# A change to a kernel

A Trainium2 kernel in Tile. Each change is traced through the code before it is run; then its result is given, and at the end why.

## The inputs

From the reference program:

~~~python
D_MODEL = 1024
BATCH = 1
SEQ = 1024
DEPTH = 1
ATT_HEADS = 8
ATT_KV_HEADS = 2
ATT_HEAD_DIM = 64
ATT_GROUP = ATT_HEADS // ATT_KV_HEADS
WINDOW = 128
ATT_BLOCK = 128
RET_HEADS = 4
RET_KEY_DIM = 128
RET_VAL_DIM = 256
RET_CHUNK = 128
D_FF = -(-8 * D_MODEL // (3 * 256)) * 256
EPS = 1e-6
ATT_Q_W = ATT_HEADS * ATT_HEAD_DIM
ATT_KV_W = ATT_KV_HEADS * ATT_HEAD_DIM
RET_QK_W = RET_HEADS * RET_KEY_DIM
RET_V_W = RET_HEADS * RET_VAL_DIM
IN_WIDTHS = (ATT_Q_W, ATT_KV_W, ATT_KV_W, RET_QK_W, RET_QK_W, RET_V_W, RET_V_W, D_MODEL, D_MODEL)
D_IN = sum(IN_WIDTHS)
HEAD_DIM = 64
D_MIX = D_MODEL
D_ATTN = D_MIX // 2
D_SGU = D_MIX - D_ATTN
N_ATTN_HEADS = D_ATTN // HEAD_DIM
N_SGU_GROUPS = D_SGU // HEAD_DIM
SGU_GROUP_DIM = D_SGU // N_SGU_GROUPS
D_IN_PROJ = 3 * D_ATTN + 2 * D_SGU
DILATED_BRANCHES = ((128, 1), (512, 4), (2048, 16))
SGU_CHUNK = 128
D_FF_2 = 4 * D_MODEL
N_REL_BUCKETS = 32
REL_MAX_DISTANCE = 1024
RMS_EPS = 1e-6
LN_EPS = 1e-5
NEG_INF = -1e30
def setup_inputs(seed=0):
    out = dict(first_inputs(seed))
    for name, value in second_inputs(seed + 1).items():
        if name != "x":
            out[name + "_2"] = value
    return out
def setup_inputs(seed=0):
    import zlib
    import numpy as np
    out = dict(_drawn_inputs(seed))
    spreads = {}
    factors = {'norm_mix': 2.763,
     'att_sinks': 28.688,
     'ret_gn_gain': 6.773,
     'norm_ffn': 3.451,
     'sgu_ln_b_2': 5.431}
    for name, (base, spread) in spreads.items():
        noise = np.random.default_rng([zlib.crc32(name.encode()), seed]).standard_normal(out[name].shape)
        drawn = base * np.exp(spread * noise) if base else spread * noise
        out[name] = __import__('jax').numpy.asarray(drawn.astype(out[name].dtype))
    for name, factor in factors.items():
        out[name] = (out[name] * factor).astype(out[name].dtype)
    return out
~~~

## The kernel

This version passes the check below. Parts that the changes do not touch are left out, as marked.

~~~python
from collections import deque
from contextlib import ExitStack
import numpy as np
import concourse.bass as bass
import concourse.tile as tile
from concourse import mybir
from concourse._compat import with_exitstack
F32 = mybir.dt.float32
F32R = mybir.dt.float32r
AF = mybir.ActivationFunctionType
ALU = mybir.AluOpType
PSUM = bass.MemoryType.PSUM
DRAM = bass.MemoryType.DRAM
P = 128
D = 1024
SEQ = 1024
NT = SEQ // P
DFF = 2816
DFF2 = 4096
EPS = 1e-6
LN_EPS = 1e-5
BIG = 3.0e38
# ... lines 23 to 30 stand in the diff
L_BIAS = L_CLS + L_BAND
def _constants():
    c = {}
    ident = np.eye(P, dtype=np.float32)
    j = np.arange(P)[:, None].astype(np.float64)
    i = np.arange(P)[None, :].astype(np.float64)
    dect, dq = [], []
    for h in range(4):
        lg = RET_LOG_G[h]
        dect.append(np.where(i >= j, np.exp(-lg * (j + 1.0)), 0.0) * 128.0 ** -0.5)
# ... lines 41 to 48 left out
    c["c_alibi"] = np.concatenate(
        [np.where(ok, -8.0 * slopes[h] * dist, -8.0e30) for h in range(8)], axis=1
    ).astype(np.float32)
    def bucket(rel):
# ... lines 53 to 56 left out
        return np.where(rel > 0, 16, 0) + np.where(n < 8, n, large)
# ... lines 58 to 73 left out
class Act:
    def __init__(self, k, name, nkt):
        self.k, self.name, self.nkt = k, name, nkt
        self.t = {}
        self.missing = set()
    def expect(self, tiles):
        self.missing |= set(tiles)
    def ensure(self, tiles):
        while self.missing & set(tiles):
            self.k.pump()
    def pair(self, kp, half):
        if (kp, half) not in self.t:
            self.t[(kp, half)] = (
                self.k.S(f"{self.name}h{kp}_{half}", [P, 2, 512], F32R),
                self.k.S(f"{self.name}l{kp}_{half}", [P, 2, 512], F32R),
            )
        return self.t[(kp, half)]
    def half(self, kt, half):
        self.ensure(range(4 * half, 4 * half + 4))
        h, l = self.t[(kt // 2, half)]
        return h[:, kt % 2, :], l[:, kt % 2, :]
    def tok(self, kt, t):
        self.ensure([t])
# ... lines 97 to 105 stand in the diff
        self.tc, self.nc, self.a = tc, tc.nc, a
        self.cp = ctx.enter_context(tc.tile_pool(name="cp", bufs=1))
        self.sp = ctx.enter_context(tc.tile_pool(name="sp", bufs=self.NS))
        self.rp = ctx.enter_context(tc.tile_pool(name="rp", bufs=2))
        self.hp = ctx.enter_context(tc.tile_pool(name="hp", bufs=6))
        self.mp = ctx.enter_context(tc.tile_pool(name="mp", bufs=24))
        self.pm = ctx.enter_context(tc.tile_pool(name="pm", bufs=4, space=PSUM))
        self.pt = ctx.enter_context(tc.tile_pool(name="pt", bufs=3, space=PSUM))
        self.pv = ctx.enter_context(tc.tile_pool(name="pv", bufs=1, space=PSUM))
        self.dp = ctx.enter_context(tc.tile_pool(name="dp", bufs=1, space=DRAM))
        self.n = 0
        self.pend, self.act = deque(), []
        self.chunks, self.pieces = [], []
        self.raw, self.raw_next, self.raw_live = {}, 0, 0
        self.n_split, self.n_used = 0, 0
        self.ready = {}
        self.ahead = 1
        self.mid_pump = True
        self.oldest, self.most = False, 99
        self.late, self.open = [], set()
        self.new = 1
        self.low = self.nc.vector
    def nm(self, s):
        self.n += 1
        return f"{s}_{self.n}"
    def S(self, name, shape=(P, 1024), dt=F32):
        return self.sp.tile(list(shape), dt, tag="s", name=self.nm(name))
    def H(self, name, shape=(P, 512), dt=F32):
        return self.hp.tile(list(shape), dt, tag="h", name=self.nm(name))
    def M(self, name, n):
        return self.mp.tile([P, 8], F32, tag="m", name=self.nm(name))[:, :n]
    def PM(self, name):
        return self.pm.tile([P, 512], F32, tag="mm", name=self.nm(name))
    def PS(self, name):
        return self.PM(name)
    def PT(self, name):
        return self.pt.tile([P, 4, P], F32, tag="tp", name=self.nm(name))
    def PV(self, name):
        return self.pv.tile([P, 512], F32, tag="pv", name=self.nm(name))
    def pump(self, new=None):
        old = list(self.act)
        if self.oldest:
            for g in old:
                self._step(g)
            old = []
        for _ in range(self.new if new is None else new):
            if not self.pend or len(self.act) >= self.most:
                break
            g = self.pend.popleft()
            self.act.append(g)
            self._step(g)
        for g in reversed(old):
            self._step(g)
# ... lines 159 to 169 left out
    def add_piece(self, key, ck, shape, src):
        def emit(r):
            hi = self.S("wh", shape, F32R)
            lo = self.S("wl", shape, F32R)
# ... lines 174 to 180 left out
    def split(self, hi, lo, s, late=False):
        self.nc.scalar.copy(hi, s)
        def rest():
            e.tensor_tensor(lo, s, hi.bitcast(F32), ALU.subtract)
        e = self.low
        if late:
            self.late.append(rest)
        else:
            rest()
    def flush(self, n=None):
        n = len(self.late) if n is None else n
        ops, self.late = self.late[:n], self.late[n:]
        for op in ops:
            op()
# ... lines 195 to 197 left out
            r = self.rp.tile([P, 2048], F32, tag="raw", name=self.nm("raw"))
# ... lines 199 to 203 left out
    def split_next(self):
        key, ck, emit = self.pieces[self.n_split]
# ... lines 206 to 219 left out
    def tick(self):
        n = len(self.late)
        for _ in range(2):
            if self.n_split < len(self.pieces) and self.n_split - self.n_used < self.ahead:
                self.split_next()
        self.flush(n)
    def get(self, key):
        while key not in self.ready:
            self.flush()
            self.split_next()
        if key in self.open:
            self.flush()
        self.n_used += 1
        return self.ready.pop(key)
# ... lines 234 to 239 left out
        for u, key in enumerate(keys):
# ... lines 241 to 243 left out
    def t2_chunk(self, wa, ca, wb, cb, keys):
        def load(s):
            return lambda r: r.rearrange("p (k s c) -> p k s c", k=8, s=2)[:, :, s, :]
        va = wa[:, ca : ca + P].rearrange("(k p) c -> p k c", p=P)
        vb = wb[:, cb : cb + P].rearrange("(k p) c -> p k c", p=P)
        ck = self.add_chunk([(load(0), va), (load(1), vb)])
        for u, key in enumerate(keys):
# ... lines 251 to 256 left out
        for u, key in enumerate(keys):
# ... lines 258 to 260 left out
    def s_chunks(self, specs):
# ... lines 262 to 280 left out
        for i in range(len(specs)):
            for n in ((2, 5, 1, 3, 6) if i == 0 else (1, 3, 6)):
                put(i, n)
            nxt = i + 1 < len(specs)
            if nxt:
                put(i + 1, 2)
            if nxt:
# ... lines 288 to 293 left out
    def s_emits(self, view, form):
# ... lines 295 to 298 left out
        def fin(src):
            t = self.S("ws", [P, 2, 4, P], F32R)
            self.split(form(t[:, 0]), form(t[:, 1]), src, late=True)
            return t[:, 0], t[:, 1]
        def comb(key, f):
            def e(r):
                tmp[key] = t = form(self.H("tc", [P, 4, P]))
# ... lines 306 to 308 left out
        sub = lambda o, x, y: nc.vector.tensor_tensor(o, x, y, ALU.subtract)
# ... lines 310 to 315 left out
            7: comb("t3", lambda r, t: sub(t, blk(r, 1, 1), blk(r, 0, 1))),
            4: comb("t4", lambda r, t: sub(t, blk(r, 1, 0), tmp["t2"])),
        }
    def d_chunks(self, w, k0, m, key, order):
        nc = self.nc
        view = lambda r: r[:, : 512 * m].rearrange("p (k c) -> p k c", k=m)
        apart = order.index(2) < order.index(6)
# ... lines 323 to 328 stand in the diff
        def piece(p, j):
            ks = slice(2 * j, min(2 * j + 2, m))
            n = ks.stop - ks.start
            def blk(kh, ch):
                if ck[kh, ch] not in self.raw:
                    self.flush()
                    self.load_raw(ck[kh, ch])
                return view(self.raw[ck[kh, ch]])[:, ks, :]
            def t1():
                tmp[j] = self.S("wt", [P, n, 512])
                sub(tmp[j], blk(0, 1), blk(0, 0))
            def emit(r):
                if apart and p == order[0] and j == 0:
                    for i in range(nj):
# ... lines 343 to 349 stand in the diff
                elif p == 3:
                    sub(blk(0, 1), blk(1, 1), blk(0, 1))
                src = (tmp[j] if p in (5, 6) or p == 4 and not apart else own[j] if p == 4 or p == 2 and apart
                       else view(r)[:, ks, :])
                hi = self.S("wh", [P, n, 512], F32R)
                lo = self.S("wl", [P, n, 512], F32R)
                self.split(hi, lo, src, late=True)
                if apart and p == 6:
                    def t4(t=tmp.pop(j)):
                        sub(own[j], own[j], t)
                    self.late.append(t4)
                elif not apart and p == 1:
                    t1()
                elif not apart and p == 2:
                    sub(tmp[j], src, tmp[j])
                if p == 4:
                    (own if apart else tmp).pop(j)
                return hi, lo
            self.add_emit(f"{key}:{p}_{j}", ck[at[p]] if p in at else None, emit)
        for p in order:
            for j in range(nj):
                piece(p, j)
    def upgrade(self, X, S):
        nc = self.nc
        add = lambda o, x, y: nc.vector.tensor_tensor(o, x, y, ALU.add)
        sub = lambda o, x, y: nc.vector.tensor_tensor(o, x, y, ALU.subtract)
        while X.missing:
            yield
        late = []
        def put(i, kp, t):
            hi, lo = self.S(f"S{i}h", [P, 2, 512], F32R), self.S(f"S{i}l", [P, 2, 512], F32R)
            nc.scalar.copy(hi, t)
            S.t[(i, kp)] = (hi, lo)
            late.append((lo, t, hi.bitcast(F32)))
        def rest():
            sub(*late.pop(0))
# ... lines 386 to 416 left out
        S.ready = True
    def s_group(self, ps, w, ops, first):
        nc = self.nc
        hi, lo = w
        for i, (xh, xl) in enumerate(ops):
# ... lines 422 to 424 left out
    def s_run(self, X, S, pairs, at={}):
# ... lines 426 to 428 left out
        A = lambda kh, th: [X.half(4 * kh + i, th) for i in range(4)]
# ... lines 430 to 494 left out
    def t_group(self, ps, w, X, half, kts, cs=0):
        nc = self.nc
        hi, lo = w
        n = len(kts)
        for i, kt in enumerate(kts):
            xh, xl = X.half(kt, half)
            wh, wl = hi[:, kt, cs : cs + P], lo[:, kt, cs : cs + P]
# ... lines 502 to 506 left out
    def t_unit(self, w, X, evac, kts=range(8)):
        for half in range(2):
# ... lines 509 to 513 left out
    def m_group(self, ps, X, t, ws, mid=None):
        nc = self.nc
        n = len(ws)
        for i, (kt, wh, wl) in enumerate(ws):
            xh, xl = X.tok(kt, t)
            nc.tensor.matmul(ps, xh, wh, start=(i == 0), stop=False)
            nc.tensor.matmul(ps, xh, wl, start=False, stop=False)
            nc.tensor.matmul(ps, xl, wh, start=False, stop=(i == n - 1))
            if n == 8 and i == 3 and self.mid_pump:
                self.pump()
                if mid is not None:
                    mid()
# ... lines 526 to 539 left out
    def to_feat(self, xn, X, t):
        X.missing.discard(t)
        self._to_feat(xn, X, t)
    def _to_feat(self, xn, X, t):
        nc = self.nc
        for q in range(2):
            tp = self.PT("tp")
            for s in range(4):
                kt = 4 * q + s
# ... lines 549 to 558 left out
    def norm_chain(self, xt, t, g_bc, X):
        nc = self.nc
        xn = self.S("xn")
        ssq = self.M("ssq", 1)
        nc.scalar.activation(xn, xt, AF.Square, accum_out=ssq)
        r = yield from self.rstd(ssq, 1, 1.0 / D, EPS)
        nc.vector.scalar_tensor_tensor(xn, xt, r, g_bc, op0=ALU.mult, op1=ALU.mult)
# ... lines 566 to 571 left out
    def plan(self):
        a = self.a
        w_in = a["w_in"][0]
        def m_full(w, c0, key):
            for c in range(2):
                self.m_chunk(w, 4 * c, 4, c0, 512, [f"{key}_{2 * c}", f"{key}_{2 * c + 1}"])
        for c in range(2):
            m_full(w_in, O_RV + 512 * c, f"rv{c}")
# ... lines 580 to 586 left out
        for c in range(2):
# ... lines 588 to 592 left out
            for u in range(2):
                def src(hi, lo, r, u=u):
                    return hi, lo, r.rearrange("p (k c) -> p k c", k=4)[:, :, u * 256 : u * 256 + 256]
                self.add_piece(f"ao{2 * c + u}", ck, [P, 4, 256], src)
        self.d_chunks(a["w_ret_o"][0], 0, 4, "ro", ORD_R)
        self.d_chunks(a["w_out"][0], 0, 4, "wo", ORD_O)
# ... lines 599 to 604 left out
        self.s_chunks(specs)
        self.dchunks = [(0, 3), (6, 4), (14, 4)]
        for k0, m in self.dchunks:
            self.d_chunks(a["w_down"][0], k0, m, f"d{k0}", ORD_D)
        w2 = a["w_in_2"][0]
        m_full(w2, 1024, "v")
        m_full(w2, 2048, "zv")
# ... lines 612 to 619 stand in the diff
        self.s_chunks(specs)
        self.echunks = [(8 * c, 4) for c in range(4)]
        for k0, m in self.echunks:
            self.d_chunks(a["w_ff2_2"][0], k0, m, f"e{k0}", ORD_E)
    def run(self):
        nc, a = self.nc, self.a
        self.plan()
        dp = self.dp
# ... lines 628 to 631 left out
        X = Act(self, "X", 8)
        X.expect(range(NT))
        xin = a["x"][0]
        g_mix = None
        for t in range(NT):
            xt = self.S("xt")
            nc.sync.dma_start(xt, xin[t * P : (t + 1) * P, :])
            if t == 0:
                g_mix = self.bcast("gmix", a["norm_mix"][0])
            self.pend.append(self.norm_chain(xt, t, g_mix, X))
# ... lines 642 to 644 left out
        for step in "100s01s010ss":
            if step == "s":
                self.split_next()
                self.flush()
            else:
                self.pump(int(step))
        rv_d = dp.tile([SEQ, 1024], F32, name="rv_d")
        for c in range(2):
            ws = [self.get(f"rv{c}_{s}") for s in range(4)]
            wl = [(kt, ws[kt // 2][0][:, kt % 2, :], ws[kt // 2][1][:, kt % 2, :]) for kt in range(8)]
            for t in range(NT):
                if c == 1 and t >= 7:
                    self.ahead = 3
# ... lines 658 to 662 left out
                vt = self.H("vt")
# ... lines 664 to 684 left out
        tp = self.PT("tp")
        nc.tensor.transpose(tp[:, 0, 0:8], self.gnr, self.ident[0:8, 0:8])
        nc.vector.tensor_scalar(self.gn2, tp[:, 0, 0:8], 0.5, None, op0=ALU.mult)
    def block1(self, X, XS):
        nc, a, dp = self.nc, self.a, self.dp
# ... lines 690 to 741 left out
        self.ahead = 4
# ... lines 743 to 747 left out
        self.ahead = 1
# ... lines 749 to 765 left out
        self.ret_chunks, self.ret_heads, rows = 32, 4, {}
# ... lines 767 to 787 left out
        self.mid_rows = rows
# ... lines 789 to 791 left out
        self.a_ok = lambda k0, p: self.ret_heads <= (2 if p == 1 else 0) if k0 == 0 else left[0] <= {1: 12, 2: 8}.get(p, 0)
# ... lines 793 to 799 left out
        for i in range(8):
# ... lines 801 to 803 left out
            for half in range(2):
                sl = slice(512 * half, 512 * half + 512)
# ... lines 806 to 819 left out
        self.ahead = WR
# ... lines 821 to 823 left out
        def gate_load():
            if finals:
                i, th = finals.popleft()
                t, sl = self.S("gm", [P, 2, 512]), slice(512 * th, 512 * th + 512)
# ... lines 828 to 830 left out
        def ro_evac(p, s, ps):
            th, ch = self.OUT[p]
# ... lines 833 to 852 left out
        for t in range(NT):
            xt = self.S("xt")
            nc.sync.dma_start(xt, xin[t * P : (t + 1) * P, :])
            res.append(xt)
        def wo_evac(p, s, ps):
            th, ch = self.OUT[p]
            t = 4 * th + s
            sl = res[t][:, 512 * ch : 512 * ch + 512]
# ... lines 861 to 864 left out
        self.ahead = WO
        self.d_run("wo", 8, 4, ORD_O, wo_evac)
        self.ffn1(X2, x1_d)
    def ffn1(self, X, x1_d):
        nc, a, dp = self.nc, self.a, self.dp
# ... lines 870 to 887 left out
        self.ahead = 3
        S = Act(self, "S", 0)
        self.pend.append(self.upgrade(X, S))
        for half in range(2):
# ... lines 892 to 897 left out
        def gate_ev(i):
            def ev(th, c, ps, add):
                t = self.S("sg", [P, 2, 512]) if (i + c, 1 - th) not in sg else sg[i + c, 1 - th][1]
                sl = t[:, th, :]
# ... lines 902 to 908 left out
        def up_ev(i):
            def ev(th, c, ps, add):
                sl, t = sg[i + c, th]
# ... lines 912 to 925 left out
        self.ahead = 3
# ... lines 927 to 935 left out
        x2_d = [dp.tile([P, 1024], F32, name=f"x2_d{t}") for t in range(NT)]
# ... lines 937 to 939 left out
        self.ahead, self.a_ahead = WD, AD
# ... lines 941 to 943 left out
        xn = {}
        def turn(t):
            while t not in xn:
                self.pump()
            self.to_feat(xn.pop(t), Z, t)
        for ci, (k0, m) in enumerate(self.dchunks):
# ... lines 950 to 953 left out
            def evac(p, s, ps):
                th, ch = self.OUT[p]
                t = 4 * th + s
                sl = res[t][:, 512 * ch : 512 * ch + 512]
                nc.vector.tensor_tensor(sl, ps, sl, ALU.add)
                if last:
                    if p == 6:
                        self.a_ahead = AL
                    if p in (2, 4):
                        self.pend.append(self.final_chain(res[t], t, gf, gm, x2_d[t], xn))
                    if p == 4 and s > 1:
                        turn(s - 2)
                elif p in (7, 4):
                    self.a_load()
            self.d_run(f"d{k0}", k0, m, ORD_D, evac)
        v_d = dp.tile([SEQ, 512], F32, name="v_d")
        self.oldest, self.most = True, 2
        self.ahead = 1
# ... lines 972 to 978 left out
        self.oldest, self.most = False, 99
        self.block2(Z, x2_d, v_d)
    def v_group(self, Z, t, wl, v_d, mid):
        nc = self.nc
        ps = self.PM("v")
        self.m_group(ps, Z, t, wl, mid)
        self.tick()
        vt = self.H("vt")
# ... lines 987 to 991 left out
    OUT = {1: (0, 0), 5: (1, 1), 6: (0, 1), 3: (0, 1), 7: (1, 1), 2: (0, 0), 4: (1, 0)}
    def d_queue(self, mid_d, chunks, orders):
        self.mid_d, self.mid_rows, self.a_ready = mid_d, {}, {}
        self.a_todo = deque((k0, m, p, j) for (k0, m), o in zip(chunks, orders) for p in o for j in range((m + 1) // 2))
        self.a_rows = deque(k0 + (i + m * (o[0] == 2)) % (2 * m) for (k0, m), o in zip(chunks, orders) for i in range(2 * m))
        self.a_tmp, self.a_done, self.a_used, self.a_ahead = {}, 0, 0, AR
        self.a_ok = lambda k0, p: True
    def a_load(self, n=1):
        for _ in range(n):
# ... lines 1001 to 1004 left out
    def a_split(self, force=False, s=0):
        if not self.a_todo:
            return
        nc = self.nc
        k0, m, p, j = self.a_todo[0]
        if not force and self.a_done - self.a_used >= self.a_ahead - s % 2 * 2:
            return
        need = [k0 + b + i for b in ((0,) if p in (1, 6, 7) else (m,) if p in (2, 4) else (0, m))
                for i in range(2 * j, min(2 * j + 2, m))]
        while not self.a_ok(k0, p) or any(i not in self.mid_rows for i in need):
            if not force:
                return
            self.pump()
        self.a_todo.popleft()
        self.a_done += 1
        n = min(2, m - 2 * j)
        hi, lo = self.S("midh", [P, n, 512], F32R), self.S("midl", [P, n, 512], F32R)
        if p == 5:
            self.a_tmp[j] = self.S("mt", [P, n, 512])
        for i in range(n):
            r0, r1 = self.mid_rows.get(k0 + 2 * j + i), self.mid_rows.get(k0 + m + 2 * j + i)
            (a11, a21), (a12, a22) = ((r[:, 0:512], r[:, 512:1024]) if r is not None else (None, None) for r in (r0, r1))
            t = self.a_tmp[j][:, i, :] if p in (5, 6, 3) else None
            e = nc.vector if p in S_DVE and self.mid_d is None else nc.gpsimd
            if p == 5:
                e.tensor_tensor(t, a21, a22, ALU.add)
            elif p == 6:
                e.tensor_tensor(t, t, a11, ALU.subtract)
            elif p == 3:
                e.tensor_tensor(t, a12, t, ALU.subtract)
            elif p == 7:
                e.tensor_tensor(a21, a11, a21, ALU.subtract)
            self.split(hi[:, i, :], lo[:, i, :], {1: a11, 7: a21, 2: a12, 4: a22}.get(p, t), late=True)
            if p == 7:
                del self.mid_rows[k0 + 2 * j + i]
            if p == 4:
                del self.mid_rows[k0 + m + 2 * j + i]
        if p == 3:
            del self.a_tmp[j]
        self.a_ready[k0, p, j] = hi, lo
    def d_first(self):
        m = self.a_todo[0][1]
        self.a_load(m)
        for _ in range((m + 1) // 2):
            yield
            yield
# ... lines 1051 to 1089 stand in the diff
        ssq = self.M("ssq", 1)
        nc.scalar.activation(xn, xt, AF.Square, accum_out=ssq)
        r = yield from self.rstd(ssq, 1, 1.0 / D, EPS)
        nc.vector.scalar_tensor_tensor(xt, xt, r, gf, op0=ALU.mult, op1=ALU.mult)
        nc.sync.dma_start(x2_d, xt)
        yield
        ssq = self.M("ssq", 1)
        nc.scalar.activation(xn, xt, AF.Square, accum_out=ssq)
        r = yield from self.rstd(ssq, 1, 1.0 / D, EPS)
        nc.vector.scalar_tensor_tensor(xn, xt, r, gm, op0=ALU.mult, op1=ALU.mult)
        done[t] = xn
    def query_operand(self):
        nc = self.nc
        q = {}
        def put(h, ps):
            q[h] = t = self.S("qst", [P, 2, 512], F32R)
            for s in range(2):
                pr = slice(64 * s, 64 * s + 64)
                nc.scalar.copy(t[pr, s, :], ps[pr, :])
            for s in range(2):
                pr, po = slice(64 * s, 64 * s + 64), slice(64 - 64 * s, 128 - 64 * s)
                nc.vector.tensor_tensor(t[po, s, :], ps[pr, :], t[pr, s, :].bitcast(F32), ALU.subtract)
        return q, put
    def key_operand(self):
        nc = self.nc
        k = [self.S("kst", dt=F32R) for _ in range(3)]
        def put(h, ps):
            sl = slice(512 * h, 512 * h + 512)
            for s in range(2):
                pr = slice(64 * s, 64 * s + 64)
                nc.scalar.copy(k[s][pr, sl], ps[pr, :])
            for s in range(2):
                pr, po = slice(64 * s, 64 * s + 64), slice(64 - 64 * s, 128 - 64 * s)
                nc.vector.tensor_tensor(k[2][pr, sl], ps[pr, :], k[s][pr, sl].bitcast(F32), ALU.subtract)
                nc.scalar.copy(k[s][po, sl], ps[pr, :])
        return k, put
    def score(self, ps, q, k, s, q0, k0, step, nk):
# ... lines 1127 to 1132 left out
        nc.tensor.matmul(ps, t[pr, s, qc], k[2][pr, kc], start=False, stop=True, skip_group_check=True)
    def att1_quad(self, n, u, aq, ak, av, att):
# ... lines 1135 to 1137 left out
        k0 = max(0, (n - 1) * P)
# ... lines 1139 to 1145 left out
        for s in range(2):
            for j in range(2):
# ... lines 1148 to 1151 left out
                nc.scalar.activation(z[:, x, :nk], z[:, x, :nk], AF.Exp, bias=nm[:, x : x + 1], scale=-1.0,
                                     accum_out=den[:, x : x + 1])
# ... lines 1154 to 1179 left out
        at = self.H("at", [P, 2, 2, 64])
# ... lines 1181 to 1184 left out
        tp = self.PM("tq").rearrange("p (a b) -> p a b", b=P)
        for j in range(2):
            nc.tensor.transpose(tp[:, j, :], at[:, j].rearrange("p s d -> p (s d)"), self.ident)
        hi, lo = att.pair(u, n // 4)
# ... lines 1189 to 1196 left out
    def retention(self, h, qd, kT, rg_d, rows):
# ... lines 1198 to 1229 left out
                nc.tensor.matmul(po, qd[:, cs], st["S"], start=False, stop=True)
# ... lines 1231 to 1236 left out
                    nc.vector.scalar_tensor_tensor(new, st["S"], gc, kv, op0=ALU.mult, op1=ALU.add)
# ... lines 1238 to 1244 left out
        def finish():
# ... lines 1246 to 1257 left out
            for half in range(2):
                for f in range(2):
# ... lines 1260 to 1262 left out
                    sl = slice(512 * half, 512 * half + 512)
# ... lines 1264 to 1269 left out
    def bias_build(self):
        nc, a, dp = self.nc, self.a, self.dp
# ... lines 1272 to 1278 left out
        for lo, hi in ((0, L_CLS), (L_CLS, L_BIAS)):
# ... lines 1280 to 1287 left out
    def bias_load(self, off, n, name, heads=range(8)):
        d2 = self.bias_d
        per = 1024 // n
        tiles = []
# ... lines 1292 to 1299 left out
    def block2(self, Z, x2_d, v_d):
        nc, a, dp = self.nc, self.a, self.dp
        self.ahead = 2
        pieces = self.pieces8
        zv = [self.S("zv", [P, 2, 512]) for _ in range(4)]
        mv = self.mp.tile([P, 8, 2], F32, tag="mv", name="lnmv", bufs=4)
        wl = pieces("zv")
# ... lines 1307 to 1331 left out
        sgu_d = [dp.tile([P, 1024], F32, name=f"sgu_d{i}") for i in range(4)]
        for t in range(NT):
            self.pend.append(self.sgu_tile(t, zv, mv, r, ln, wsT, bT, mix_d))
        self.ahead = 1
        qs, ks = [], []
# ... lines 1337 to 1340 left out
        for i in range(4):
            mx = self.S("mix")
            nc.sync.dma_start(mx, mix_d[i])
            def gate(h, ps):
                g = self.H("g")
                nc.scalar.activation(g, ps, AF.Gelu_apprx_tanh)
                nc.vector.tensor_tensor(g, g, mx[:, 512 * h : 512 * h + 512], ALU.mult)
                nc.sync.dma_start(sgu_d[i][:, 512 * h : 512 * h + 512], g)
            self.t_unit(self.get(f"zu{i}"), Z, gate)
# ... lines 1350 to 1355 left out
        cls_d = dp.tile([SEQ, 2, 264], F32, name="cls_d")
        cls = [self.dil_quad("c", (c, qb), u, qs, ks, vc, cb, cls_d)
               for u in range(2) for qb in range(2) for c in range(4)]
        for i in range(2):
            k, put = self.key_operand()
            ks.append(k)
            self.t_unit(self.get(f"k{i}"), Z, put)
        w = [self.get(f"k{i}") for i in (2, 3)]
        self.ahead = 0
        puts = []
        for i in range(2):
            k, put = self.key_operand()
            ks.append(k)
            puts.append(put)
        for half in range(2):
            if half == 1:
                vc_load(0)
                cb += self.bias_load(0, 384, "cb", range(4))
                self.pend.extend(cls)
            for i in range(2):
                ps = self.PM("mm")
                self.t_group(ps, w[i], Z, half, range(8))
                puts[i](half, ps)
                if half == 1 and i == 0:
                    for c in range(1, 4):
                        vc_load(c)
# ... lines 1382 to 1390 stand in the diff
            nc.sync.dma_start(vb[m // 2][0 : hi - lo, m % 2, :], v_d[lo:hi, :])
# ... lines 1392 to 1462 stand in the diff
        nc.vector.tensor_tensor(ssq, sq[:, t, 0:1], sq[:, t, 1:2], ALU.add)
        r = yield from self.rstd(ssq, 1, 1.0 / D, EPS)
        nc.vector.scalar_tensor_tensor(y, y, r, gpo, op0=ALU.mult, op1=ALU.mult)
        nc.vector.tensor_tensor(xt, xt, y, ALU.add)
        nc.sync.dma_start(x3_d, xt)
        yield
        ssq = self.M("ssq", 1)
        nc.scalar.activation(y, xt, AF.Square, accum_out=ssq)
        r = yield from self.rstd(ssq, 1, 1.0 / D, EPS)
        nc.vector.scalar_tensor_tensor(y, xt, r, gpf, op0=ALU.mult, op1=ALU.mult)
        done[t] = y
    def ffn2(self, X, x3_d, turns):
        nc, a, dp = self.nc, self.a, self.dp
        mid_d = [dp.tile([P, 1024], F32, name=f"mid2_d{i}") for i in range(DFF2 // P)]
        def relu2(i, th, ps, add):
            f = self.H("f")
            src = ps
            if add is not None:
# ... lines 1481 to 1483 left out
            nc.scalar.activation(f, f, AF.Square)
            nc.sync.dma_start(mid_d[i][:, 512 * th : 512 * th + 512], f)
        self.ahead = 2
        S = Act(self, "S", 0)
        self.pend.append(self.upgrade(X, S))
        w = {}
        for half in range(2):
            for i in range(4):
                if half == 0:
                    w[i] = self.get(f"f{i}")
                ps = self.PM("f")
                self.t_group(ps, w[i], X, half, range(8))
                self.tick()
                relu2(i, half, ps, None)
                self.pump()
# ... lines 1499 to 1502 left out
        self.ahead = 3
# ... lines 1504 to 1508 left out
        self.ahead, self.a_ahead = WE, AE
        X.t.clear()
        S.t.clear()
        ys = [self.S("y2") for _ in range(NT)]
        for ci, (k0, m) in enumerate(self.echunks):
            last = ci == len(self.echunks) - 1
            if last:
                gpo = self.bcast("gpo2", a["g_post_ffn_2"][0])
            sq, yg, xs = {}, {}, {}
            def evac(p, s, ps):
                th, ch = self.OUT[p]
                t = 4 * th + s
                sl = ys[t][:, 512 * ch : 512 * ch + 512]
                if ci == 0 and p in (ORD_E[0], 5, 6, 4):
                    nc.scalar.copy(sl, ps)
                else:
                    nc.vector.tensor_tensor(sl, ps, sl, ALU.add)
                if p in (7, 4) and not last:
                    self.a_load()
                if last and p == 6:
                    self.a_ahead = AL
                if last and p in (3, 7):
                    xs[t] = self.S("x3")
                    nc.sync.dma_start(xs[t], x3_d[t])
                    sq[t] = q = self.M("osq", 2)
                    nc.scalar.activation(self.H("junk"), sl, AF.Square, accum_out=q[:, 0:1])
                    nc.gpsimd.tensor_scalar(q[:, 0:1], q[:, 0:1], 1.0 / D, EPS, op0=ALU.mult, op1=ALU.add)
                    yg[t] = self.S("yg")
                    nc.gpsimd.tensor_tensor(yg[t][:, 512 * ch : 512 * ch + 512], sl, gpo[:, 512 * ch : 512 * ch + 512], ALU.mult)
                if last and p in (2, 4):
                    nc.scalar.activation(self.H("junk"), sl, AF.Square, accum_out=sq[t][:, 1:2])
                    nc.vector.tensor_tensor(yg[t][:, 512 * ch : 512 * ch + 512], sl, gpo[:, 512 * ch : 512 * ch + 512], ALU.mult)
                    self.pend.append(self.out_chain(yg.pop(t), xs.pop(t), t, sq[t]))
            self.d_run(f"e{k0}", k0, m, ORD_E, evac)
        self.drain()
    def out_chain(self, yg, xt, t, sq):
        nc = self.nc
        r = yield from self.rstd(sq[:, 1:2], 1, 1.0 / D, sq[:, 0:1])
        for ch in range(2):
            sl = slice(512 * ch, 512 * ch + 512)
            if ch == 1 and t < 6:
                nc.scalar.activation(yg[:, sl], yg[:, sl], AF.Copy, scale=r)
                nc.gpsimd.tensor_tensor(yg[:, sl], yg[:, sl], xt[:, sl], ALU.add)
            else:
                nc.vector.scalar_tensor_tensor(yg[:, sl], yg[:, sl], r, xt[:, sl], op0=ALU.mult, op1=ALU.add)
            nc.sync.dma_start(self.a["out"][0][t * P : (t + 1) * P, sl], yg[:, sl])
    def sgu_tile(self, t, zv, mv, r, ln, wsT, bT, mix_d):
        nc = self.nc
        z = zv[t // 2][:, t % 2, :]
        nc.vector.tensor_scalar(z, z, mv[:, t, 0:1], r[:, t : t + 1], op0=ALU.subtract, op1=ALU.mult)
        nc.gpsimd.tensor_tensor(z, z, ln[:, 0, :], ALU.mult)
        nc.gpsimd.tensor_tensor(z, z, ln[:, 1, :], ALU.add)
        yield
        yield
        ps = self.PM("sgu").rearrange("p (k t) -> p k t", k=4)
        for g in range(8):
            pr = slice(64 * (g % 2), 64 * (g % 2) + 64)
            nc.tensor.matmul(ps[pr, g // 2, :], z[:, 64 * g : 64 * g + 64], wsT[:, g, :], start=True, stop=True)
# ... lines 1567 to 1588 stand in the diff
            q0, k0, step, nk, b0 = c + 512 * qb, c, 4, 256, 128 - 128 * qb
            segs = [(0, P, vt[c][:, 0, :]), (P, P, vt[c][:, 1, :])]
            co = self.H("co", [P, 264])
        else:
            n = where
            lo, hi = max(0, P * n - 64), min(SEQ, P * n + 192)
            q0, k0, step, nk, b0 = n * P, lo, 1, hi - lo, lo - (P * n - 64)
            segs = []
            for m in (n, n + 1):
                a0, a1 = max(0, P * m - 64), min(SEQ, P * m + 64)
                segs.append((a0 - lo, a1 - a0, vt[m // 2][0 : a1 - a0, m % 2, :]))
            x2 = self.S("xc", [P, 2, 264])
            nc.sync.dma_start(x2[:, 0, :], cls_d[n * P : n * P + P, u, :])
            co = x2[:, 1, :]
        sc = [self.PS("sc") for _ in range(2)]
        for j in range(2):
            for s in range(2):
                self.score(sc[s][:, 256 * j : 256 * j + nk], qs[2 * u + j], ks[2 * u + j], s, q0, k0, step, nk)
        z = self.S("z", [P, 4, 256])
        for s in range(2):
            for j in range(2):
                h, x = 4 * u + 2 * j + s, 2 * j + s
                nmc = co[:, 256 + x : 257 + x]
                nc.vector.tensor_tensor_reduce(
                    out=z[:, x, :nk], in0=sc[s][:, 256 * j : 256 * j + nk], in1=bias[h][:, b0 : b0 + nk], scale=-0.125,
                    scalar=BIG, op0=ALU.add, op1=ALU.min, accum_out=nmc)
                nc.scalar.activation(z[:, x, :nk], z[:, x, :nk], AF.Exp, bias=nmc, scale=-1.0,
                                     accum_out=co[:, 260 + x : 261 + x])
        yield
        pT = self.S("pT", [P, 8, P])
        for g in range(2):
            tp = self.PT("tp")
            for x in range(2):
                for e, (o, w, _) in enumerate(segs):
                    nc.tensor.transpose(tp[0:w, 2 * x + e, :], z[:, 2 * g + x, o : o + w], self.ident)
            if kind == "c" or segs[0][1] == segs[1][1]:
                if g == 0:
                    nc.scalar.copy(pT[:, 0:4, :], tp)
                else:
                    nc.vector.tensor_copy(pT[:, 4:8, :], tp)
            else:
                for e, (o, w, _) in enumerate(segs):
                    src = tp.rearrange("p (x e) q -> p x e q", e=2)[0:w, :, e, :]
                    dst = pT[:, 4 * g : 4 * g + 4, :].rearrange("p (x e) q -> p x e q", e=2)[0:w, :, e, :]
                    if g == 0:
                        nc.scalar.copy(dst, src)
                    else:
                        nc.vector.tensor_copy(dst, src)
        yield
        pv = self.PV("pv")
# ... lines 1639 to 1644 left out
        if kind == "c":
            nc.sync.dma_start(cls_d.rearrange("(j r) u c -> r j u c", r=4)[c, P * qb : P * qb + P, u, :], co)
            return
        d, e = (self.mp.tile([P, 2, 4], F32, tag="d2", name=self.nm("d2"), bufs=6) for _ in range(2))
        mn, rc = self.M("mn", 4), self.M("rc", 4)
        nc.vector.tensor_tensor(mn, x2[:, 0, 256:260], x2[:, 1, 256:260], ALU.min)
        nc.vector.tensor_tensor(d, mn[:, None, :].to_broadcast([P, 2, 4]), x2[:, :, 256:260], ALU.subtract)
        nc.scalar.activation(e, d, AF.Exp)
        yield
        nc.vector.tensor_tensor(d, e, x2[:, :, 260:264], ALU.mult)
        nc.vector.tensor_tensor(rc, d[:, 0, :], d[:, 1, :], ALU.add)
        nc.vector.reciprocal(rc, rc)
        nc.gpsimd.tensor_tensor(e, e, rc[:, None, :].to_broadcast([P, 2, 4]), ALU.mult)
        for i in range(2):
            v = x2[:, i, 0:256].rearrange("p (h d) -> p h d", d=64)
            nc.gpsimd.tensor_tensor(v, v, e[:, i, :, None].to_broadcast([P, 4, 64]), ALU.mult)
        nc.gpsimd.tensor_tensor(co[:, 0:256], co[:, 0:256], x2[:, 0, 0:256], ALU.add)
        yield
        yield
        yield
# ... lines 1665 to 1675 stand in the diff
        Kern(ctx, tc, args).run()
_INS = ['x', 'norm_mix', 'w_in', 'att_sinks', 'ret_gn_gain', 'w_att_o', 'w_ret_o', 'w_out', 'norm_ffn', 'w_gate',
        'w_up', 'w_down', 'final_norm', 'g_pre_mix_2', 'w_in_2', 'sgu_ln_g_2', 'sgu_ln_b_2', 'sgu_w_2', 'sgu_b_2',
        'w_out_2', 'g_post_mix_2', 'g_pre_ffn_2', 'w_ff1_2', 'w_ff2_2', 'g_post_ffn_2', 'rel_bias_2']
_OUT = (1, 1024, 1024)
def kernel(**inputs):
    import concourse.bacc as _bacc
# ... lines 1683 to 1687 left out
    for name, arr in data.items():
        arrays[f"in_{name}_dram"] = arr
        args[name] = nc.dram_tensor(f"in_{name}_dram", arr.shape, mybir.dt.from_np(arr.dtype), kind="ExternalInput").ap()
    args["out"] = nc.dram_tensor("out_0_dram", _OUT, F32, kind="ExternalOutput").ap()
# ... lines 1692 to 1695 left out
~~~

## The check

Each version is built for the chip and then run in the instruction-level simulator with its race detector on. The run must end, and the outputs must be finite and agree with the reference within bounds. A version can fail by a data race, a semaphore race, a deadlock, NaN or inf, wrong values, a read of memory that it has not written, or a refusal by the build. The simulator fills memory that was never written with NaN and refuses most reads of bytes that still belong to an earlier tile. Tile gives a tile its slot at its first write; tiles of one tag take their slots in the order in which the code first writes them, while other ready work may be reordered; a deadlock over slots is found when the kernel is built.

## Change 1, to the kernel above

~~~diff
--- before.py
+++ after.py
@@ -23,8 +23,10 @@
 O_AQ, O_AK, O_AV, O_RQ, O_RK, O_RV, O_RG, O_GA, O_GR = 0, 512, 640, 768, 1280, 1792, 2816, 3840, 4864
 RET_LOG_G = np.log(1.0 - np.exp2(-5.0 - np.arange(4, dtype=np.float64)))
 ORD_R, ORD_O, ORD_D, ORD_E = (1, 2, 5, 6, 3, 7, 4), (1, 2, 5, 6, 3, 7, 4), (1, 5, 6, 3, 2, 7, 4), (1, 5, 6, 3, 2, 7, 4)
+ORD_P = (2, 1, 5, 6, 3, 7, 4)
 S_DVE = (5,3)
 FL = 8
+WP, WQ, AQ = 1, 2, 4
 WAO, WR, WO, WD, WE, AR, AD, AE, AL = 2, 2, 2, 2, 2, 4, 4, 4, 4
 L_CLS = 512
 L_BAND = 384
@@ -97,9 +99,6 @@
         h, l = self.t[(kt // 2, t // 4)]
         o = (t % 4) * P
         return h[:, kt % 2, o : o + P], l[:, kt % 2, o : o + P]
-class MixAct(Act):
-    def ensure(self, tiles):
-        super().ensure([x for t in tiles for x in (t, ("s", t))])
 class Kern:
     NS = 43
     def __init__(self, ctx, tc, a):
@@ -323,6 +322,7 @@
         ck = {(kh, ch): self.add_chunk([self.w_cols(w, k0 + m * kh, m, 512 * ch, 512)])
               for kh, ch in ((0, 0), (0, 1), (1, 1), (1, 0))[: 3 if apart else 4]}
         at = {1: (0, 0), 3: (1, 1), 7: (0, 1), 2: (0, 0) if apart else (1, 0)}
+        assert order[1] != 5 or not apart
         tmp, own = {}, {}
         sub = lambda o, x, y: nc.gpsimd.tensor_tensor(o, x, y, ALU.subtract)
         nj = (m + 1) // 2
@@ -343,7 +343,7 @@
                         r0, k = (k0 + m + 2 * i) * P, min(2, m - 2 * i)
                         own[i] = self.S("wr", [P, k, 512])
                         nc.sync.dma_start(own[i], w[r0 : r0 + k * P, 0:512].rearrange("(k p) c -> p k c", p=P))
-                if p == 2 and apart:
+                if p == order[1] and apart:
                     t1()
                 elif p == 6:
                     sub(tmp[j], blk(1, 1), tmp[j])
@@ -612,8 +612,7 @@
         for nm, c0 in (("q", 0), ("zu", 1536), ("k", 512)):
             for i in range(2):
                 self.t_chunk(w2, c0 + 256 * i, [f"{nm}{2 * i}", f"{nm}{2 * i + 1}"])
-        for ch in range(2):
-            m_full(a["w_out_2"][0], 512 * ch, f"wp{ch}")
+        self.d_chunks(a["w_out_2"][0], 0, 4, "wp", ORD_P)
         for i in range(2):
             self.t_chunk(a["w_ff1_2"][0], 256 * i, [f"f{2 * i}", f"f{2 * i + 1}"])
         specs = [(f"F{i}", a["w_ff1_2"][0], P * i, P * i + P) for i in range(4, DFF2 // P, 2)]
@@ -1051,39 +1050,40 @@
             self.a_split(True)
         self.flush()
     def d_run(self, key, k0, m, order, evac, feat=False):
-        nc = self.nc
-        nj = (m + 1) // 2
         acc = {}
         for p in order:
-            while (k0, p, nj - 1) not in self.a_ready:
-                self.a_split(True)
+            ops = self.d_ops(key, k0, m, p)
+            if p in (5, 2):
+                acc[p] = [self.PT("db").rearrange("p a b -> p (a b)") for _ in range(3)] + [self.PV("db")]
+            elif p == 1:
+                acc[p] = [self.PM("da") for _ in range(4)]
+            else:
+                acc[p] = acc[5 if p == 3 else 1]
+            for s in range(4):
+                self.d_tile(acc[p][s], s, ops, m, p, feat)
+                evac(p, s, acc[p][s])
+                self.pump()
+    def d_ops(self, key, k0, m, p):
+        nj = (m + 1) // 2
+        while (k0, p, nj - 1) not in self.a_ready:
+            self.a_split(True)
+        self.flush()
+        self.a_used += nj
+        return [self.a_ready.pop((k0, p, j)) for j in range(nj)], [self.get(f"{key}:{p}_{j}") for j in range(nj)]
+    def d_tile(self, ps, s, ops, m, p, feat=False):
+        nc = self.nc
+        for kt in range(m):
+            (xh, xl), (wh, wl) = ((z[:, kt % 2] for z in q[kt // 2]) for q in ops)
+            if feat:
+                xh, xl, wh, wl = wh, wl, xh, xl
+            xh, xl = xh[:, P * s : P * s + P], xl[:, P * s : P * s + P]
+            nc.tensor.matmul(ps, xh, wh, start=(kt == 0 and p in (1, 5, 2)), stop=False, skip_group_check=True)
+            nc.tensor.matmul(ps, xh, wl, start=False, stop=False, skip_group_check=True)
+            nc.tensor.matmul(ps, xl, wh, start=False, stop=(kt == m - 1), skip_group_check=True)
+        if self.late:
             self.flush()
-            A = [self.a_ready.pop((k0, p, j)) for j in range(nj)]
-            self.a_used += nj
-            W = [self.get(f"{key}:{p}_{j}") for j in range(nj)]
-            if p == 1 or p == order[0]:
-                acc = [self.PM("da") for _ in range(4)]
-                acc1 = acc
-            elif p in (5, 2):
-                acc = [self.PT("db").rearrange("p a b -> p (a b)") for _ in range(3)] + [self.PV("db")]
-                acc5 = acc
-            else:
-                acc = acc5 if p == 3 else acc1
-            for s in range(4):
-                for kt in range(m):
-                    (xh, xl), (wh, wl) = ((z[:, kt % 2] for z in q[kt // 2]) for q in (A, W))
-                    if feat:
-                        xh, xl, wh, wl = wh, wl, xh, xl
-                    xh, xl = xh[:, P * s : P * s + P], xl[:, P * s : P * s + P]
-                    nc.tensor.matmul(acc[s], xh, wh, start=(kt == 0 and p in (1, 5, 2)), stop=False, skip_group_check=True)
-                    nc.tensor.matmul(acc[s], xh, wl, start=False, stop=False, skip_group_check=True)
-                    nc.tensor.matmul(acc[s], xl, wh, start=False, stop=(kt == m - 1), skip_group_check=True)
-                if self.late:
-                    self.flush()
-                self.tick()
-                self.a_split(s=s)
-                evac(p, s, acc[s])
-                self.pump()
+        self.tick()
+        self.a_split(s=s)
     def final_chain(self, xt, t, gf, gm, x2_d, done):
         nc = self.nc
         xn = self.S("xn")
@@ -1382,9 +1382,8 @@
                 self.pump()
         w.clear()
         cb += self.bias_load(0, 384, "cb", range(4, 8))
-        MX = MixAct(self, "mx", 8)
-        MX.expect(range(NT))
-        MX.expect(("s", t) for t in range(NT))
+        rows = {i: self.S("mx") for i in range(4)}
+        mixed = set()
         vb = [self.S("vb", [P, 2, 512]) for _ in range(5)]
         for m in range(9):
             lo, hi = max(0, P * m - 64), min(SEQ, P * m + 64)
@@ -1392,71 +1391,68 @@
         bb = self.bias_load(L_CLS, 256, "bb")
         while self.pend:
             self.pump()
-        ys = []
+        self.d_queue(None, [(0, 4)], [ORD_P])
+        self.mid_rows = rows
+        self.a_ok = lambda k0, p: p == 2 or all((1, n) in mixed for n in range(4 if p == 1 else 8))
+        ys = {}
         sq = self.mp.tile([P, 8, 2], F32, tag="mv", name="msq", bufs=4)
-        def wp_group(t, ch, wl):
-            if ch == 0:
-                ys.append(self.S("y"))
-            ps = self.PM("wp")
-            self.m_group(ps, MX, t, wl)
-            if ch == 0 or t >= 5:
-                self.tick()
+        x3_d = [dp.tile([P, 1024], F32, name=f"x3_d{t}") for t in range(NT)]
+        X3 = Act(self, "h3", 8)
+        X3.expect(range(NT))
+        xs, xn = {}, {}
+        def turn(t):
+            while t not in xn:
+                self.pump()
+            self.to_feat(xn.pop(t), X3, t)
+        def wp_evac(p, s, ps):
+            th, ch = self.OUT[p]
+            t = 4 * th + s
+            if p in (2, 5):
+                ys[t] = self.S("y")
             sl = ys[t][:, 512 * ch : 512 * ch + 512]
-            nc.scalar.copy(sl, ps)
-            nc.scalar.activation(self.H("junk"), sl, AF.Square, accum_out=sq[:, t, ch : ch + 1])
+            if p in (2, 5, 6, 4):
+                nc.scalar.copy(sl, ps)
+            else:
+                nc.vector.tensor_tensor(sl, ps, sl, ALU.add)
+            x = 4 * (p == 7) if p in (6, 7) and s == 3 else t + 1 if p in (3, 4) and s < 3 else None
+            if x is not None:
+                xs[x] = self.S("x2")
+                nc.sync.dma_start(xs[x], x2_d[x])
+            if p in (1, 3, 7, 4):
+                nc.scalar.activation(self.H("junk"), sl, AF.Square, accum_out=sq[:, t, ch : ch + 1])
+            if p in (3, 4):
+                self.pend.append(self.post_chain(ys[t] if p == 4 else ys.pop(t), xs.pop(t), t, sq, gpo, gpf, x3_d[t], xn))
+            if p == 4:
+                turn(s)
         FIRST = 12
         self.low = nc.gpsimd
-        wl = None
         for u in range(2):
             for n in range(NT):
-                self.pend.append(self.dil_quad("b", n, u, qs, ks, vb, bb, cls_d, MX))
+                self.pend.append(self.dil_quad("b", n, u, qs, ks, vb, bb, cls_d, rows, mixed))
                 self.pump()
                 i = NT * u + n
-                if i == 7:
-                    self.pend.append(self.sgu_in(0, sgu_d, MX))
-                if i in (5, 7, 9, 11):
+                if i == 6:
+                    for k in range(4):
+                        rows[4 + k] = self.S("sgr")
+                        nc.sync.dma_start(rows[4 + k], sgu_d[k])
+                if i in (8, 10):
+                    self.a_split(True)
                     self.ahead += 1
                     self.tick()
                 if i >= FIRST:
                     if i == FIRST:
-                        wl = pieces("wp0")
-                    self.ahead = 0
-                    wp_group(i - FIRST, 0, wl)
-                if i == 13:
-                    self.pend.append(self.sgu_in(1, sgu_d, MX))
+                        ops = self.d_ops("wp", 0, 4, 2)
+                    self.ahead = WP if i > FIRST + 1 else 0
+                    ps = self.PM("wp")
+                    self.d_tile(ps, i - FIRST, ops, 4, 2)
+                    wp_evac(2, i - FIRST, ps)
+                    self.pump(0)
         gpo = self.bcast("gpo", a["g_post_mix_2"][0])
         gpf = self.bcast("gpf", a["g_pre_ffn_2"][0])
-        x3_d = [dp.tile([P, 1024], F32, name=f"x3_d{t}") for t in range(NT)]
-        xs = []
-        X3 = Act(self, "h3", 8)
-        X3.expect(range(NT))
-        self.ahead = 2
         self.low = nc.vector
-        xn = {}
-        LAG = 2
-        def turn(t):
-            while t not in xn:
-                self.pump()
-            self.to_feat(xn.pop(t), X3, t)
-        self.oldest, self.most = True, 2
-        for ch in range(2):
-            if ch == 1:
-                wl = pieces("wp1")
-            for t in range(NT):
-                if ch == 0 and t < 2 * NT - FIRST:
-                    continue
-                if ch == 1:
-                    xt = self.S("x2")
-                    nc.sync.dma_start(xt, x2_d[t])
-                    xs.append(xt)
-                wp_group(t, ch, wl)
-                if ch == 1:
-                    self.pend.append(self.post_chain(ys[t], xs[t], t, sq, gpo, gpf, x3_d[t], xn))
-                    if t >= LAG:
-                        turn(t - LAG)
-                    self.pump()
-        self.oldest, self.most = False, 99
-        self.ffn2(X3, x3_d, [lambda t=t: turn(t) for t in range(NT - LAG, NT)])
+        self.ahead, self.a_ahead = WQ, AQ
+        self.d_run("wp", 0, 4, ORD_P[1:], wp_evac)
+        self.ffn2(X3, x3_d, [lambda t=t: turn(t) for t in range(4, NT)])
     def post_chain(self, y, xt, t, sq, gpo, gpf, x3_d, done):
         nc = self.nc
         ssq = self.M("ssq", 1)
@@ -1567,22 +1563,7 @@
         m = self.H("mx", [P, 4, P])
         nc.vector.tensor_tensor(m, ps, bT, ALU.add)
         nc.sync.dma_start(mix_d[:, :, t * P : t * P + P].rearrange("k p t -> p k t"), m)
-    def sgu_in(self, half, sgu_d, MX):
-        def load(i):
-            r = self.H("sgr")
-            self.nc.sync.dma_start(r, sgu_d[i][:, 512 * half : 512 * half + 512])
-            return r
-        nxt = load(0)
-        yield
-        for i in range(4):
-            r, nxt = nxt, (load(i + 1) if i < 3 else None)
-            yield
-            hi, lo = MX.pair(2 + i // 2, half)
-            self.flush()
-            self.split(hi[:, i % 2, :], lo[:, i % 2, :], r, late=True)
-        self.flush()
-        MX.missing -= {("s", 4 * half + t) for t in range(4)}
-    def dil_quad(self, kind, where, u, qs, ks, vt, bias, cls_d, MX=None):
+    def dil_quad(self, kind, where, u, qs, ks, vt, bias, cls_d, rows=None, mixed=None):
         nc = self.nc
         if kind == "c":
             c, qb = where
@@ -1665,11 +1646,9 @@
         tp = self.PM("tq").rearrange("p (a b) -> p a b", b=P)
         for j in range(2):
             nc.tensor.transpose(tp[:, j, :], co[:, P * j : P * j + P], self.ident)
-        hi, lo = (z[:, :, (n % 4) * P : (n % 4) * P + P] for z in MX.pair(u, n // 4))
-        nc.scalar.copy(hi, tp[:, 0:2, :])
-        nc.vector.tensor_tensor(lo, tp[:, 0:2, :], hi.bitcast(F32), ALU.subtract)
-        if u == 1:
-            MX.missing.discard(n)
+        for j in range(2):
+            (nc.scalar.copy if j == 0 else nc.vector.tensor_copy)(rows[2 * u + j][:, P * n : P * n + P], tp[:, j, :])
+        mixed.add((u, n))
 @with_exitstack
 def kernel_body(ctx: ExitStack, tc: tile.TileContext, args: dict):
     with tc.manual_schedule():
~~~

### Trace

1. The diff, hunk by hunk.
 - Constants: `ORD_P`, `WP`, `WQ`, `AQ` are added.
 - `MixAct` is removed.
 - `d_chunks`: an assert, and `t1()` moves from `p == 2` to `p == order[1]`.
 - `plan`: the `wp0`/`wp1` pieces become `d_chunks(..., "wp", ORD_P)`, in tag "s" and the raw tiles.
 - `d_run` is split into `d_ops` and `d_tile`; it takes PSUM tags "mm" (4 slots), "tp" (3) and "pv" (1).
 - `block2`: `MX` becomes `rows`/`mixed`; the output product becomes a seven-product scheme, product 2 inside the quad loop and the rest in `d_run`.
 - `sgu_in` is removed; `dil_quad` now ends by copying `tq` into `rows` and adding to `mixed`.

2. Weights. `apart` is true, since 2 precedes 6 in `ORD_P`. `own` is loaded at `p == order[0]`, which is 2. `t1()` runs at p = 1, and `tmp[j]` is B12-B11 before p = 5 reads it as `src`. p = 6 makes B22-B12+B11, p = 3 turns blk(0,1) into B22-B12, p = 7 reads that, and p = 4 reads `own` = B21 minus the p = 6 operand. For `ORD_R` and `ORD_O`, `order[1]` is 2, so they are unchanged. For `ORD_D` and `ORD_E`, `apart` is false (2 follows 6), so the assert holds. The weight operands are the right ones.

3. Products and evacuation. `OUT` sends 2 and 1 to (0,0), 5 and 7 to (1,1), 6 and 3 to (0,1), and 4 to (1,0). In `wp_evac`, 2 creates `ys[0..3]` and copies; 1 adds. 5 creates `ys[4..7]` and copies half 1; 7 adds. 6 copies and 3 adds; 4 copies. Each half's square is taken at its final product: 1, 3, 7, 4. Every half is written before it is added to, so no NaN arises here.

4. Residual loads. p = 6, s = 3 loads x = 0; p = 3, s = 0..2 loads 1..3; p = 7, s = 3 loads 4; p = 4, s = 0..2 loads 5..7. `xs.pop(t)` at p = 3 and 4 always finds its key. `gpo` and `gpf` are assigned before `d_run`, and p = 2 does not use them.

5. Left operands. For p = 2, `need` is rows 4,5 and then 6,7, loaded at i = 6 as `sgr`. `a_split(True)` at i = 8 and 10 makes j = 0 and 1, so `d_ops` at i = 12 finds both. `a_ok` gates p = 1 on (1,0..3) and later products on (1,0..7). The u = 0 quads started earlier and have the same number of steps, so their columns are written too. No unwritten column is read.

6. PSUM holding. `acc[1] = [self.PM("da") for _ in range(4)]` is written at p = 1, accumulated at 6, 7 and 4, and read at each evacuation. `self.pm` has `bufs=4`, all under tag "mm". From the p = 1, s = 3 write until the p = 4 evacuation of s = 0, no "mm" slot is free. `dil_quad` ends with `tp = self.PM("tq")`, the same tag. Question: has every quad written its `tq` before the fourth accumulator is written?

7. Steps per quad. For kind "b" the printed yields are: after `z`, after `pT`, after `nc.scalar.activation(e, d, AF.Exp)`, and three in a row before `tq`. That is six yields, so `tq` is written in step 7. Lines 1639 to 1644 are left out; a yield there would only make the count larger. The body of `_step` is left out too; it is taken as one advance, as its use in `pump` shows.

8. Pumps by hand. `while self.pend: self.pump()` leaves `pend` empty before the loop. Iteration i appends quad i, and `pump()` gives it step 1 and every older one a step. For i >= 12 there is also `self.pump(0)`, which steps the active ones without starting another. `d_tile`, `tick` and `wp_evac(2, ...)` show no pump.
 - Quad 11 (u = 1, n = 3): 1 at i = 11; 2,3 at i = 12; 4,5 at i = 13; 6,7 at i = 14. Done.
 - Quad 12: 2, 4, 6, then 7 at i = 15. Done.
 - Quad 13: 6 steps at loop end. Quad 14: 4. Quad 15: 2.

9. Does `d_run` pump before p = 1? `d_ops` for p = 1 calls `a_split(True)` if j = 1 is not ready. Its inner `pump` runs only while `a_ok` fails or a row is absent. Quads 8 to 11 are done by step 8 and rows 0..3 exist, so it does not pump. The two `bcast` calls and `get` show no pump call where printed.

10. The p = 1 loop. After each `d_tile` and `evac` comes one `self.pump()`.
 - s = 0: acc 0 written; quad 13 reaches 7 (`tq`, a free slot), quad 14 reaches 5, quad 15 reaches 3.
 - s = 1: acc 1 written; quad 14 at 6, quad 15 at 4.
 - s = 2: acc 2 written; quad 14 at 7, its `tq` takes the fourth slot and its two copies release it; quad 15 at 5.
 - s = 3: acc 3 takes that slot; quad 15 at 6.
 All four slots now hold `da`, with quad 15's `tq` unwritten.

11. Can the `tq` of quad 15 be served later? p = 5 enters `d_ops`; `a_ok` needs (1,7) in `mixed`, so `a_split(True)` pumps. Quad 15 takes step 7 and issues the transposes into a fifth "mm" tile. Python goes on, since `mixed.add((u, n))` happens at trace time. In the traced order, the first write of this `tq` follows acc 3 and needs a slot. A slot frees only after acc 0 is last read, at the p = 4 evacuation. That read follows the p = 6, 7 and 4 matmuls into acc 0. Those take split operands from rows 2 and 3, for instance p = 6's `t`, built from p = 5's `a21 + a22`, whose columns 896 to 1023 are copied from this very `tq`. The wait is circular, and no reordering of other ready work can break it.

12. Could the tags differ? `PS` returns `self.PM`, and `PM` fixes `tag="mm"`; quad 15's `sc` tiles were served earlier, but `tq` is the fifth claimant. "tp" and "pv" are separate and safe: p = 5 starts only after all quads have ended. The former loop used one `PM` at a time and dropped it, so it never held four across a quad.

13. Remaining places. `ffn2` receives four turns, and the lines that call them are left out; that is not judged. The "s" total cannot be formed from the printed lines. In `rows` the copies run on ScalarE and VectorE from PSUM to SBUF in F32; the Trainium skill's PSUM page permits those reads. GpSimd touches only SBUF in the new code.

14. Weighing. Arithmetic, gating and operand legality close. The one fault is the slot cycle on tag "mm": four held accumulators against the last quad's `tq`, two pumps too late by the printed count. It follows from the traced order, not from timing, so the forecast is that the build finds a deadlock over slots. The residual doubt is the unseen body of `_step` and any pump in left-out helpers.

Verdict before the run: it deadlocks (chance of passing: 10 in 100).

### Result

The version deadlocked.

~~~text
DeadlockException: Deadlock detected!
Tile raw_2652_15361 (needed by I-15362, InstDMACopy from kernel.py::199) is waiting for a slot of tag 'raw' of pool 'rp' (bufs=2); all of that tag's slots are held by raw_2209_13113, raw_2601_15093.
Tile tq_2621_15201 (needed by I-15202, InstMatmult from kernel.py::1648) is waiting for a slot of tag 'mm' of pool 'pm' (bufs=4); all of that tag's slots are held by da_2602_15095, da_2603_15096, da_2604_15097, da_2605_15098.
If the tiles on a line above must be live at the same time, raise bufs= for their tag or give some of them another tag.
  line 1671, in kernel: with tile.TileContext(nc) as tc:
~~~

## Trying a fix

Steps 8 to 11 already found this. tq_2621_15201 is quad 15's tile, waiting behind da_2602_15095 to da_2605_15098, the four "mm" slots. The raw_2652_15361 line is likely a consequence: a later load behind weight work that the stalled products hold up. Quad 15 must finish before `d_run`.

~~~diff
--- before.py
+++ after.py
@@ -1448,4 +1448,6 @@
                     wp_evac(2, i - FIRST, ps)
                     self.pump(0)
+        while len(mixed) < 2 * NT:
+            self.pump()
         gpo = self.bcast("gpo", a["g_post_mix_2"][0])
         gpf = self.bcast("gpf", a["g_pre_ffn_2"][0])
~~~

The loop steps quads 13 to 15 until all sixteen pairs are in `mixed`, so every `tq` is written and copied before the first `da`. The post chains added later show no "mm" tile, and `turn` takes "tp" only after product 7 has released it. The risk is a hidden second fault: the total of tag "s" against 43 slots, or the order of raw loads, neither of which can be fully counted from printed lines. A pass is likely. Chance of passing: 77 in 100.

The patched version passed the check.

The run confirms that tracing the remaining quads before `d_run` ends the stall; the patched version was not run on a chip. The patch cures the fault. It gives up the interleaving of the last quads' steps with product 1, more than needed: with `tq` in tag "mm" and its four slots, only each `tq`'s first write has to precede the fourth accumulator's. "quad 15's tile" and "quads 13 to 15" are likely only, since they rest on left-out lines 1639 to 1644 and `_step`. The try names the wrong product for "tp": products 5 and 3 hold those accumulators and product 7 adds into the "mm" ones, so it is product 3's evacuation that releases "tp", before `turn` is called in product 4.

## Why change 1 failed

The rule that decides the case comes from the statement of the check: a tile gets its slot at its first write, and tiles of one tag are first written in code order. A `tq` traced after the fourth accumulator therefore waits for an accumulator's last read, and products 6 and 7 come before that read while needing columns that this `tq` fills. Before the change, `wp_group` took one "mm" tile, evacuated it and dropped it, so a late quad always found a slot.

On a chip. The build stops while the instructions are being ordered, so no program exists and nothing reaches a chip.

The trace in hindsight. The forecast was right, and steps 6 to 11 decided it. One detail of step 11 is false: it counts p = 4 among the products that take operands from rows 2 and 3, but p = 4 splits `a22`, from rows 4 to 7; the cycle closes through 6 and 7. Step 10's claim that only quad 15's `tq` is late rests on a count of six yields with lines 1639 to 1644 left out, and on `_step`, also left out. The message names one waiting `tq` but not its quad, so the result does not settle that count. The trace did not foresee the `raw` wait, which was gone once the quads were finished first. The `ffn2` turns and the total of tag "s" left open in step 13 were not settled by the failing run; the patched version passed the check.

To carry over. When a change holds every slot of a tag at once, check that each other tile of that tag that is needed by the work before the first release is first written before the last slot is taken. Where generators write such tiles, count the pumps that drive them.
